# A change to a kernel

A Trainium2 kernel in raw Bass. Each change is traced through the code before it is run; then its result is given, and at the end why.

## The inputs

From the reference program:

~~~python
D_MODEL = 1024
BATCH = 1
SEQ = 256
DEPTH = 2
N_MIXERS = 2
SB_HEADS = 16
SB_HEAD_DIM = D_MODEL // SB_HEADS
SB_BLOCK = 128
RET_HEADS = 4
RET_QK_DIM = D_MODEL // RET_HEADS
RET_V_DIM = 2 * D_MODEL // RET_HEADS
RET_CHUNK = 128
ROPE_BASE = 10000.0
MLP_HIDDEN = 4 * D_MODEL
RMS_EPS = 1e-6
GN_EPS = 1e-6
N_SB_LAYERS = (DEPTH + N_MIXERS - 1) // N_MIXERS
N_RET_LAYERS = DEPTH // N_MIXERS
F32 = jnp.float32
N_A_LAYERS = DEPTH // 2
N_B_LAYERS = DEPTH - N_A_LAYERS
EPS = 1e-6
NEG_INF = -1e30
ROPE_THETA = 10000.0
GLA_HEADS = 4
GLA_DK = D_MODEL // (2 * GLA_HEADS)
GLA_DV = D_MODEL // GLA_HEADS
GLA_GATE_RANK = 16
GLA_TAU = 16.0
GLA_CHUNK = 64
GLA_IN = 2 * GLA_HEADS * GLA_DK + 2 * GLA_HEADS * GLA_DV + GLA_GATE_RANK
NSA_HEADS = 16
NSA_KV_HEADS = 4
NSA_GROUP = NSA_HEADS // NSA_KV_HEADS
NSA_HEAD_DIM = D_MODEL // NSA_HEADS
CMP_BLOCK = 32
CMP_STRIDE = 16
CMP_HIDDEN = 4 * NSA_HEAD_DIM
SEL_BLOCK = 64
SEL_TOPK = 16
WINDOW = 512
NSA_QCHUNK = 32
FFN_DIM = 2816
def setup_inputs(seed=0):
    out = dict(first_inputs(seed))
    for name, value in second_inputs(seed + 1).items():
        if name != "x":
            out[name + "_2"] = value
    return out
def setup_inputs(seed=0):
    import zlib
    import numpy as np
    out = dict(_drawn_inputs(seed))
    spreads = {}
    factors = {'norm_ffn_2': 3.129,
     'gla_norm_2': 4.837,
     'kv_norm_2': 8.0,
     'cmp_pe_k_2': 64.0,
     'cmp_pe_v_2': 64.0,
     'ffn_conv_b_2': 3.095,
     'norm_final_2': 8.678}
    for name, (base, spread) in spreads.items():
        noise = np.random.default_rng([zlib.crc32(name.encode()), seed]).standard_normal(out[name].shape)
        drawn = base * np.exp(spread * noise) if base else spread * noise
        out[name] = __import__('jax').numpy.asarray(drawn.astype(out[name].dtype))
    for name, factor in factors.items():
        out[name] = (out[name] * factor).astype(out[name].dtype)
    return out
~~~

## The kernel

This version passes the check below. Parts that the changes do not touch are left out, as marked.

~~~python
import numpy as np
import concourse.bass as bass
from concourse import mybir
F32 = mybir.dt.float32
F32R = mybir.dt.float32r
I32 = mybir.dt.int32
ALU = mybir.AluOpType
ACT = mybir.ActivationFunctionType
AX = mybir.AxisListType
T = 256
D = 1024
P = 128
# ... lines 13 to 22 left out
FFN_TILES = 2816 // P
FFN_C = FFN_TILES // 2
# ... lines 25 to 52 left out
G_FFN = (128, 179)
# ... lines 54 to 56 left out
def build(nc, ws, small, narrow, tables, decay, rows, x_in, out):
    from contextlib import ExitStack
    ctx = ExitStack()
    with ctx:
# ... lines 61 to 78 left out
        ps = ctx.enter_context(nc.psum_tensor("ps", [P, 8, 512], F32))
# ... lines 80 to 126 left out
                v = gl_x[:, 2 * p:2 * p + 2, :]
            else:
                n = T >> (l - 1)
                v = gl_t[:, 2 * p:2 * p + 2, T - 2 * n:T - n]
            return v.rearrange("p a (b c) -> p a b c", c=2)
        gl_low32, gl_w32 = gl_x[:, 0, :], region(14848, N_LOW)
        y_flat = y_hi[:, :, :].rearrange("p a t -> p (a t)")
        gl_w, gl_alpha, gl_low = y_flat[:, 0:N_LOW], y_flat[:, N_LOW:N_LOW + 512], y_lo[:, 0, :]
        ns_kd = region(0, 2, NSA_KV, T)
        ns_raw = region(2048, 2, NSA_KV, T)
        ns_s4 = [region(2048 + 768 * s, 2, 384) for s in range(3)] + [region(15104, 2, 384)]
        ns_slot = [0, 1, 2, 0, 1, 2, 0, 3, 1, 2, 0, 3, 1, 2, 0, 3]
        ns_s = [ns_s4[s] for s in ns_slot]
        ns_before = [max([j for j in range(it) if ns_slot[j] == ns_slot[it]], default=None) for it in range(16)]
        ns_kvs = region(4352, 2, 2, T)
        ns_x = region(5376, 2, 16, 60)
        ns_p = [region(4352 + 768 * s, 2, 384) for s in range(4)]
        ns_k, ns_t1 = region(7424, 2, 2, T), region(8448, 2, 2, T)
        ns_vbd = region(7424, 2, 8, 64)
        ns_cs, ns_cp = region(8448, TT, 16, CMP), region(8960, 4, P)
        ns_v = region(9472, TT, 512)
        ns_q, ns_qr = region(10496, KT, T), region(12544, KT, T)
        ns_t2 = [region(14592, 2, T), region(15616, 2, T)]
        ns_gt, ns_pre = region(15104, T), region(15104, 2, T)
        ns_h = region(15616, 4, 2, 64)
        ns_kc = region(16128, NSA_KV, 2 * CMP)
        ns_hv = region(16256, 2, 2, P)
        ns_gate = region(16768, TT, 48)
        ns_m, ns_l, ns_f = (region(16960 + 16 * j, 4, 2, 2) for j in range(3))
        ns_cm, ns_cl = region(16896, TT, 16), region(16928, TT, 16)
        ns_xf = x_both[:, :, :, :].rearrange("p a b t -> p (a b t)")
        ns_xhf, ns_xlf = ns_xf[:, 0:KT * T], ns_xf[:, KT * T:2 * KT * T]
        ns_xh, ns_xl = (x[:, 0:1920].rearrange("p (i l n) -> p i l n", i=2, n=60) for x in (ns_xhf, ns_xlf))
        ns_cmp_at = ps[:, 4:6, 384:512]
        ns_o = ps[:, 6:8, 384:512]
        ns_bank = (3, 0, 4, 5)
        loaded, rest_loaded, narrow_in = sem("small_loaded"), sem("small_rest_loaded"), sem("narrow_loaded")
        x_loaded = [[sem(f"x_loaded{t}{c}") for c in range(2)] for t in range(TT)]
        quarter_done, first_quarter = sem("quarter_of_stage_done"), sem("first_weights_quarter")
        tab_in, row_in = sem("tables_loaded"), sem("row_loaded")
        weights_in = [sem(f"weights_in{s}") for s in range(RAW)]
        hi_ready, lo_ready = sem("piece_hi"), sem("piece_lo")
        done = sem("piece_done")
        n_ready = sem("narrow_split")
        ss_ready, ms_ready, rstd_ready = sem("sumsq_ready"), sem("meansq_ready"), sem("rstd_ready")
        xs_ready, xt_done = [sem(f"xs_ready{c}") for c in range(2)], sem("norm_transposed")
        fold_ready, out_gained = sem("rstd_folded"), sem("output_gained")
        scale_done, scale_ready = sem("token_scale_spread"), sem("token_scale_ready")
        gains_ready, ones_ready = sem("gains_ready"), sem("ones_ready")
        xT_hi, xT_lo = sem("xT_hi"), sem("xT_lo")
        h_ready = sem("h_ready")
        pow_ready = sem("power_ready")
        act_step, dve_step = sem("act_step"), sem("dve_step")
        stored = sem("stored")
        def bank(u):
            return u if u < 2 else 4 + u % 4
        def pair_bank(u):
            return 2 * u if u < 2 else 4 + 2 * (u % 2)
        def xt_at(n, t, b):
            at = ((1, 2, 5, 6), (3, 4, 7, 8))[t][b] if n == 0 else 4 * t + b + 1
            return 8 * XT_OF[n] + at
        def turned_at(n, t, b):
            return xt_at(n, t, b) - 8 * (n in ("7b", 8))
        def plus(n, turn, each):
            return n if turn is None else turn * each + n
        class Hidden:
            def __init__(self, g0, chunks, dn, ahead, slots, closing):
                self.g0, self.chunks, self.dn, self.ahead, self.slots = g0, chunks, dn, ahead, slots
                self.closing = closing
            def up(self, c):
                return self.g0 + 2 * c + self.dn * max(c - self.ahead, 0)
            def down(self, c):
                return self.g0 + 2 * min(c + self.ahead + 1, self.chunks) + self.dn * c
            def tiles(self, c):
                n = 2 * self.dn
                return [n * (c % self.slots) + i for i in range(n)]
            def run(self, up, down):
                for c in range(self.chunks + self.ahead):
                    if c < self.chunks:
                        up(c)
                    if c >= self.ahead:
                        down(c - self.ahead)
        mlp_h = [Hidden(g, MLP_C, 2, 1, 2, 1) for g in G_MLP]
        ffn_h = [Hidden(g, FFN_C, 1, 3, 4, 2) for g in G_FFN]
        H_AT = [0, 4, 8, 12, 16, 18, 22, 26, 30, 34]
        XT_OF = {0: 0, 1: 1, 2: 2, 3: 3, 5: 4, 6: 5, 7: 6, "7b": 7, 8: 8}
        SCALE_OF = {0: 0, 2: 1, 5: 2, 6: 3, 7: 4, 8: 5}
        GAIN_OF = {0: 0, 1: 1, 2: 2, 3: 3, 5: 4, 6: 5, 7: 6, "7b": 7, 8: 8}
        sb_qk, ret_freed, gla_qk = sem("sb_qk"), sem("ret_freed"), sem("gla_qk")
        sb_v_in, ret_vg, gla_vr = sem("sb_values"), sem("ret_values_gates"), sem("gla_values_gates")
        gla_low_in, gla_alpha = sem("gla_low"), sem("gla_alpha")
        nsa_v_in, nsa_kv, nsa_raw_in = sem("nsa_values"), sem("nsa_kv_scaled"), sem("nsa_raw")
        nsa_gate_in, nsa_q_in, nsa_sin = sem("nsa_gates"), sem("nsa_q_scaled"), sem("nsa_sin_product")
        nsa_gate_scaled = sem("nsa_gates_scaled")
        sb_z = sem("sb_z")
        sb_kept, sb_taken = sem("sb_kept"), sem("sb_taken")
        sb_left_in = sem("sb_left")
        sb_weights = sem("sb_weights")
        sb_wmasked = sem("sb_wmasked")
        sb_turned, sb_turned_in = sem("sb_weights_transposed"), sem("sb_weights_transposed_copied")
        sb_out = sem("sb_out")
        sb_out_copied = sem("sb_out_copied")
        sb_out_hi = sem("sb_out_hi")
        ret_qk = sem("ret_qk")
        ret_scores = sem("ret_scores")
        ret_decayed = sem("ret_decayed")
        ret_parts_hi, ret_parts_lo = sem("ret_parts_hi"), sem("ret_parts_lo")
        ret_o = sem("ret_o")
        ret_o_free = sem("ret_o_free")
        ret_var = sem("ret_var")
        ret_rstd = sem("ret_rstd")
        ret_y = sem("ret_y")
        ret_transposed = sem("ret_transposed")
        ret_yT_hi = sem("ret_yT_hi")
        ret_yT_lo = sem("ret_yT_lo")
        gla_small_proj = sem("gla_small_proj")
        gla_logit = sem("gla_logit")
        gla_exp = sem("gla_exp")
        gla_log = sem("gla_log")
        gla_decay = sem("gla_decay")
        gla_level = [sem(f"gla_level{p}") for p in range(2)]
        gla_copied = [sem(f"gla_level_copied{p}") for p in range(2)]
        gla_queries = [sem(f"gla_queries{p}") for p in range(2)]
        gla_keys = [sem(f"gla_keys{p}") for p in range(2)]
        gla_totals = [sem(f"gla_totals{p}") for p in range(2)]
        gla_across_in = sem("gla_across")
        gla_o = sem("gla_o")
        gla_sumsq = sem("gla_sumsq")
        gla_meansq = sem("gla_meansq")
        gla_rstd = sem("gla_rstd")
        gla_y = sem("gla_y")
        gla_transposed = sem("gla_transposed")
        gla_yT_hi = sem("gla_yT_hi")
        gla_yT_lo = sem("gla_yT_lo")
        gla_gate = sem("gla_gate")
        gla_softplus = sem("gla_softplus")
        gla_tree_zero = sem("gla_tree_zero")
        nsa_blocks_f32 = sem("nsa_blocks_f32")
        nsa_blocks_hi = sem("nsa_blocks_hi")
        nsa_kd_other = sem("nsa_kd_other_half")
        nsa_pT_copied2 = sem("nsa_pT_copied2")
        nsa_swapped, nsa_gates_turned = sem("nsa_swapped"), sem("nsa_gates_turned")
        nsa_cos_product = sem("nsa_cos_product")
        nsa_cmp_scores_copied = sem("nsa_cmp_scores_copied")
        nsa_inner_hidden = sem("nsa_inner_hidden")
        nsa_small_proj = sem("nsa_small_proj")
        nsa_blocks = sem("nsa_blocks")
        nsa_hidden = sem("nsa_hidden")
        nsa_square = sem("nsa_square")
        nsa_inner = sem("nsa_inner")
        nsa_tanh = sem("nsa_tanh")
        nsa_gelu = sem("nsa_gelu")
        nsa_cmp_kv = sem("nsa_cmp_kv")
        nsa_kc = sem("nsa_kc")
        nsa_vbd = sem("nsa_vbd")
        nsa_roped = sem("nsa_roped")
        nsa_kd = sem("nsa_kd")
        nsa_cmp_scores = sem("nsa_cmp_scores")
        nsa_cmp_shifted = sem("nsa_cmp_shifted")
        nsa_cmp_exp = sem("nsa_cmp_exp")
        nsa_cmp_p = sem("nsa_cmp_p")
        nsa_cmp_pT = sem("nsa_cmp_pT")
        nsa_cmp_pT_copied = sem("nsa_cmp_pT_copied")
        nsa_scores = sem("nsa_scores")
        nsa_masked = sem("nsa_masked")
        nsa_max = sem("nsa_max")
        nsa_exp = sem("nsa_exp")
# ... lines 294 to 297 left out
        nsa_o = sem("nsa_o")
        nsa_oT_hi = sem("nsa_oT_hi")
        nsa_oT_lo = sem("nsa_oT_lo")
# ... lines 301 to 435 left out
        def _(pe):
# ... lines 437 to 893 left out
            hidden(6, ffn_h[0], ffn_s[0], ffn_s[1], 7)
# ... lines 895 to 902 left out
            pe.wait_ge(nsa_v_in, 2)
            pe.wait_ge(scale_ready, SCALE_OF[7] + 1)
            pe.wait_ge(tab_in, 80)
            swap = tab[:, C_SWAP:C_SWAP + P]
            mixed = (y_hi, y_lo)
            def ns_swap(i):
                if i < 2:
                    pe.wait_ge(nsa_kv, 3 + i)
                else:
                    pe.wait_ge(nsa_q_in, i - 1)
                b, src = (4 + i, ns_k[:, i, :, :]) if i < 2 else (i % 2, ns_q[:, 2 * (i - 2):2 * (i - 2) + 2, :])
                mm(ps[:, b, :], swap, src, start=True, stop=True).then_inc(nsa_swapped, 1)
            def ns_first(i, e, mid=None):
                g = G_NSA + 7 + 2 * i + e
                s = g % RING
                pe.wait_ge(nsa_blocks, i + 1)
                for l in range(8):
                    if l == 4 and mid is not None:
                        mid()
                    if l % 4 == 0:
                        split(g, l // 4)
                    w, x = l * 256, (16 * i + 8 * e + l) * 60
                    r = mm3(ps[0:60, 2 + i, 0:256], ns_xhf[:, x:x + 60], ns_xlf[:, x:x + 60],
                            w_hi[:, s, w:w + 256], w_lo[:, s, w:w + 256], e + l == 0, e * l == 7)
                r.then_inc(done, 1)
            def ns_hidden_t():
                for i in range(2):
                    pe.wait_ge(nsa_inner_hidden, i + 1)
                    for c in range(2):
                        r = nc.tensor.transpose(ps[:, 2 + i, 256 + c * 64:256 + c * 64 + 60],
                                                ns_pre[0:60, i, c * P:(c + 1) * P], ident[0:60, 0:60])
                    r.then_inc(nsa_hidden, 1)
            def ns_cmp_kv():
                pe.wait_ge(nsa_gelu, 3)
                for c in range(2):
                    r = mm(ps[:, 2, 384:448], sm[:, S_W2K + c * P:S_W2K + (c + 1) * P], ns_h[:, 2, c, :],
                           start=c == 0, stop=c == 1)
                r.then_inc(nsa_cmp_kv, 1)
                for g in range(2):
                    for c in range(2):
                        r = mm(ps[:, 3, 384 + g * 64:384 + (g + 1) * 64], ns_hv[:, g, c, :],
                               sm[:, S_W2V + c * 64:S_W2V + (c + 1) * 64], start=c == 0, stop=c == 1)
                r.then_inc(nsa_cmp_kv, 1)
            def ns_cmp_qk(c):
                pe.wait_ge(nsa_kc, 1)
                pe.wait_ge(nsa_vbd, 2)
                pe.wait_ge(nsa_q_in, 2 * c + 2)
                pe.wait_ge(nsa_max, 5 + c)
                for t in range(TT):
                    for j in range(4):
                        pr, at = 4 * c + j, j * 2 * CMP
                        r = mm(ns_cmp_at[:, t, at:at + 2 * CMP], ns_q[:, pr, t * P:(t + 1) * P], ns_kc[:, pr // 2, :],
                               start=True, stop=True, skip_group_check=True)
                r.then_inc(nsa_cmp_scores, 1)
            def ns_cmp_t(c):
                pe.wait_ge(nsa_cmp_p, c + 1)
                pe.wait_ge(nsa_max, 6 + 4 * c)
                for t in range(TT):
                    r = nc.tensor.transpose(ns_cmp_at[:, t, :], ns_cs[:, t, 8 * c:8 * c + 8, :], ident)
                r.then_inc(nsa_cmp_pT, 1)
            def ns_qk(it):
                pr, br = it // 2, it % 2
                if it < 2:
                    pe.wait_ge(nsa_kd_other, it + 1)
                    pe.wait_ge(nsa_sin, 2)
                if it >= 5:
                    pe.wait_ge(nsa_cmp_scores_copied, 1 if it < 6 else 2)
                if it >= 6:
                    pe.wait_ge(nsa_cmp_pT_copied, 1 if it < 10 else 2)
                pe.wait_ge(nsa_roped, pr // 2 + 1)
                if it:
                    pe.wait_ge(nsa_max, it)
                for t in range(TT):
                    for i in range(2):
                        v = slice(64 * i, 64 * i + 64)
                        r = mm(ps[:, 4 + i, P * t:P * (2 * t + 1)], ns_qr[v, pr, t * P:(t + 1) * P],
                               ns_kd[v, br, pr // 2, 0:P * (t + 1)], start=t == 0, stop=True, skip_group_check=True)
                r.then_inc(nsa_scores, 1)
            def ns_t(it):
                pe.wait_ge(nsa_p, it + 1)
                if it:
                    pe.wait_ge(nsa_pT_copied, it)
                    pe.wait_ge(nsa_pT_copied2, it)
                if it >= 4:
                    pe.wait_ge(nsa_oT_lo, max(it // 2, 2))
                for i in range(2):
                    for j in range(3):
                        r = nc.tensor.transpose(ps[:, 6 + i, j * P:(j + 1) * P],
                                                ns_s[it][:, i, j * P:(j + 1) * P], ident)
                r.then_inc(nsa_pT, 1)
            def ns_pv(pr):
                pe.wait_ge(nsa_pT_copied, max(2 * pr + 2, 4))
                pe.wait_ge(nsa_pT_copied2, max(2 * pr + 2, 4))
                pe.wait_ge(nsa_cmp_pT_copied, pr // 4 + 1)
                if pr:
                    pe.wait_ge(nsa_oT_lo, pr)
                for t in range(TT):
                    mm(ns_o[:, t, :], ns_vbd[:, pr // 4, 2 * (pr % 4):2 * (pr % 4) + 2, :], ns_cp[:, 2 * (pr // 4) + t, :],
                       start=True, stop=False, skip_group_check=True)
                for br in range(2):
                    v = ns_v[:, :, br * 256 + (pr // 2) * 64:br * 256 + (pr // 2) * 64 + 64]
                    for n, (t, s) in enumerate(((0, 0), (1, 0), (1, 1))):
                        for i in range(2):
                            r = mm(ps[64 * i:64 * i + 64, 6 + t, 384:512], v[:, s, :],
                                   ns_p[(2 * pr + br) % 4][:, i, n * P:(n + 1) * P], start=False,
                                   stop=br == 1 and s == t, skip_group_check=True)
                r.then_inc(nsa_o, 1)
            filled = [0]
            def ns_fill(halves=2):
                for _ in range(halves):
                    n = filled[0]
                    filled[0] += 1
                    i, k, t, j = (n // 8, n // 4 % 2, n // 2 % 2, n % 4) if n < 16 else (2, n // 2 % 2, 0, n % 2)
                    if n == 0:
                        pe.wait_ge(nsa_sin, 6)
                    if (k, n) in ((0, 8 * i), (1, 8 * i + 4), (1, 18)):
                        pe.wait_ge(nsa_oT_lo, 2 * i + k + 1)
                        split(G_NSA + 14 + i, k)
                    g, c, v = G_NSA + 14 + i, k * D + (j % 2) * 512, slice(t * P, (t + 1) * P)
                    r = mm3(ps[:, j, :], x_hi[:, 2 * i + k, v], x_lo[:, 2 * i + k, v],
                            w_hi[:, g % RING, c:c + 512], w_lo[:, g % RING, c:c + 512], i + k == 0, False)
                    if n in (7, 15):
                        r.then_inc(done, 1)
            pe.wait_ge(nsa_kv, 2)
            transposed(G_NSA + 6, 0, first="7b", src=mixed, mid=lambda: (ns_swap(0), ns_swap(1)))
            pe.wait_ge(n_ready, 2)
            for k in range(KT):
                w = n_both[:, 96 * k:96 * (k + 1)]
                mm(ps[0:96, 1, 0:T], w, y_hi[:, k, :], start=k == 0, stop=False, skip_group_check=True)
                r = mm(ps[0:96, 1, 0:T], w, y_lo[:, k, :], start=False, stop=k == KT - 1, skip_group_check=True)
            r.then_inc(nsa_small_proj, 1)
            ns_swap(2)
            ns_first(0, 0)
            pe.wait_ge(nsa_gate_scaled, 1)
            for t in range(TT):
                r = mm(ps[:, 1, T + t * 64:T + t * 64 + 48], ns_gt[0:96, t * P:(t + 1) * P],
                       tab[0:96, C_PAIR:C_PAIR + 48], start=True, stop=True, skip_group_check=True)
            r.then_inc(nsa_gates_turned, 1)
            ns_qk(0)
            ns_first(0, 1)
            ns_qk(1)
            ns_first(1, 0)
            ns_t(0)
            ns_qk(2)
            ns_first(1, 1)
            ns_t(1)
            ns_qk(3)
            pe.wait_ge(nsa_gate_in, 1)
            transposed(G_NSA + 11, 1, src=mixed, mid=lambda: (ns_hidden_t(), ns_t(2)))
            ns_t(3)
            ns_swap(3)
            transposed(G_NSA + 12, 0, src=mixed, mid=lambda: (ns_cmp_kv(), ns_qk(4)))
            ns_cmp_qk(0)
            ns_swap(4)
            ns_qk(5)
            pe.wait_ge(nsa_roped, 2)
            transposed(G_NSA + 13, 1, src=mixed, late=lambda: ns_cmp_t(0))
            ns_pv(0)
            ns_swap(5)
            ns_cmp_qk(1)
            ns_pv(1)
            ns_qk(6)
            ns_fill(1)
            ns_qk(7)
            ns_fill(1)
            for pr in range(2, 8):
                ns_t(2 * pr)
                if pr == 2:
# ... lines 1071 to 1083 left out
            pe.wait_ge(nsa_oT_lo, 7)
            close([(G_NSA + 16, (4, 5)), (G_NSA + 17, (6, 7))], 8, {(1, 1): (nsa_oT_lo, 8)}, src=(x_hi, x_lo), begun=1)
            hidden(8, ffn_h[1], ffn_s[0], ffn_s[1], None, FFN_TILES)
        @block.scalar
        def _(act):
# ... lines 1089 to 1165 left out
            def ffn(n):
                freed, ready, base, tap, conv_done, sl, pr, hh, low, scaled_in = ffn_s
                at = n * FFN_TILES
                st = ffn_h[n]
# ... lines 1170 to 1411 left out
            norm(7, G_FFN[0] + 31, G_FFN[0] + 32)
# ... lines 1413 to 1556 left out
        def _(dve):
# ... lines 1558 to 1676 left out
            def ffn(n):
                freed, ready, base, tap, conv_done, sl, pr, hh, low, scaled_in = ffn_s
                at = n * FFN_TILES
                st = ffn_h[n]
# ... lines 1681 to 2003 left out
            residual(7, G_FFN[0] + 32, 7, between=late)
            norm(7, G_FFN[0] + 31, G_FFN[0] + 32)
# ... lines 2006 to 2108 left out
            def ns_lo(pr):
                dve.wait_ge(nsa_oT_hi, pr + 1)
                V.tensor_tensor(x_lo[:, pr, :].rearrange("p (t n) -> p t n", n=P), ns_o,
                                x_hi[:, pr, :].bitcast(F32).rearrange("p (t n) -> p t n", n=P), ALU.subtract)\
                 .then_inc(nsa_oT_lo, 1)
# ... lines 2114 to 2225 left out
            residuals[0] += 1
            g = G_FFN[1] + 32
            dve.wait_ge(row_in, 48)
            residual_part(9, g, 0, 0)
            out_gain(0, 0)
            residual_part(9, g, 0, 1)
            out_gain(0, 1)
            out_mean_square(0, 0)
            out_mean_square(0, 1)
            residual_part(9, g, 1, 0)
            out_gain(1, 0)
            out_scale(0)
            out_mean_square(1, 0)
            residual_part(9, g, 1, 1)
            out_gain(1, 1)
            out_mean_square(1, 1)
            out_scale(1)
def constants():
    f = np.float32
    c = np.zeros((4, P, TAB), f)
    decay = np.zeros((P, DECAY), f)
    i = np.arange(P)
    for at in (0, T):
        c[0, :, C_DEAD + at:C_DEAD + at + P] = i[None, :] >= i[:, None]
    pos = np.arange(T, dtype=f)
    inv = (f(1.0) / (f(10000.0) ** np.linspace(0.0, 1.0, P, dtype=f))).astype(f)
    ang = (inv[:, None] * pos[None, :]).astype(f)
    c[1, :, C_COS:C_COS + T], c[1, :, C_SIN:C_SIN + T] = np.cos(ang), np.sin(ang)
    lg = np.log1p(-np.exp2(-5.0 - np.arange(RET_HEADS)))
    for hd in range(RET_HEADS):
        for n, (s0, t0, w) in enumerate(((0, 0, T), (P, P, P))):
            rel = (t0 + np.arange(w))[None, :] - (s0 + i)[:, None]
            dec = np.where(rel >= 0, np.exp(lg[hd] * np.maximum(rel, 0)), 0.0) * 256 ** -0.5
            decay[:, 384 * hd + n * T:384 * hd + n * T + w] = dec
    c[2, :, C_LEVEL:C_LEVEL + P] = np.eye(P)
    for l in range(1, 8):
        m = 1 << l
        same = i[:, None] // m == i[None, :] // m
        c[2, :, C_LEVEL + l * P:C_LEVEL + (l + 1) * P] = same & (i[:, None] % m < m // 2) & (i[None, :] % m >= m // 2)
    inv = (f(10000.0) ** (-np.arange(32, dtype=f) / f(32))).astype(f)
    ang = (inv[i % 32][:, None] * pos[None, :]).astype(f)
    c[3, :, C_RCOS:C_RCOS + T] = np.cos(ang)
    c[3, :, C_RSIN:C_RSIN + T] = np.sin(ang) * np.where(i % 64 < 32, -1.0, 1.0)[:, None]
    partner = np.where(i % 64 < 32, i + 32, i - 32)
    c[3, partner, C_SWAP + i] = 1.0
    causal = np.where(i[None, :] <= i[:, None], 0.0, NEG)
    c[3, :, C_CAUSAL:C_CAUSAL + P] = causal
    c[3, :, C_CAUSAL + T:C_CAUSAL + 384] = causal
    n = np.arange(CMP)
    for t in range(TT):
        ok = (n[None, :] * 16 + 31 <= (t * P + i)[:, None]) & (n[None, :] < CMP - 1)
        c[3, :, C_CADD + t * CMP:C_CADD + (t + 1) * CMP] = np.where(ok, 0.0, NEG)
        c[3, :, C_CMUL + t * CMP:C_CMUL + (t + 1) * CMP] = ok
    c[3, :, C_BD:C_BD + 8] = 0.5 * (i[:, None] // CMP == np.arange(8)[None, :])
    c[3, 0:96, C_PAIR:C_PAIR + 48] = np.tile(np.eye(48), (2, 1))
    return c, decay
def kernel(**inputs):
    import concourse.bacc as bacc
    from concourse.bass_utils import run_bass_kernel_spmd
    a = {k: np.asarray(v) for k, v in inputs.items()}
    ws = []
    def cols(w, c):
        ws.append(w[:, c].reshape(KT, P, 256).transpose(1, 0, 2).reshape(P, PIECE))
    def both(w, c0):
        for r in (0, 512):
            ws.append(w[r:r + 512, c0:c0 + 512].reshape(4, P, 512).transpose(1, 0, 2).reshape(P, PIECE))
    def rows_(w, r):
        ws.append(w[r:r + 256].reshape(2, P, D).transpose(1, 0, 2).reshape(P, PIECE))
    def hidden(up, down, chunks, dn, ahead):
        for c in range(chunks + ahead):
            if c < chunks:
                for ix in up(c):
                    cols(*ix)
            if c >= ahead:
                for i in range(dn):
                    rows_(down, 256 * (dn * (c - ahead) + i))
    def mlp(n):
        w = a["w_mlp_up"][n]
        hidden(lambda c: [(w, slice(512 * c + 256 * i, 512 * c + 256 * (i + 1))) for i in range(2)],
               a["w_mlp_down"][n], MLP_C, 2, 1)
    def ffn(n):
        w, f = a["ffn_w_up_2"][n], FFN_TILES * P
        hidden(lambda c: [(w, np.concatenate([s * f + u * P + np.arange(P) for s in range(2)]))
                          for u in (2 * c, 2 * c + 1)], a["ffn_w_down_2"][n], FFN_C, 1, 3)
    def mixer(w, n_cols, n_both, out, first=0):
        for j in range(first):
            both(w, 256 * n_cols + 512 * j)
        for j in range(n_cols):
            cols(w, slice(256 * j, 256 * (j + 1)))
        for j in range(first, n_both):
            both(w, 256 * n_cols + 512 * j)
        for r in range(0, out.shape[0], 256):
            rows_(out, r)
    w = a["w_sb_in"][0]
    both(w, 2 * D)
    for u in range(4):
        if u == 3:
            both(w, 2 * D + 512)
        for c in (0, D):
            cols(w, slice(c + 256 * u, c + 256 * (u + 1)))
    for r in range(0, D, 256):
        rows_(a["w_sb_out"][0], r)
    mlp(0)
    mixer(a["w_ret_in"][0], 8, 8, a["w_ret_out"][0], first=1)
    mlp(1)
    w = a["gla_w_in_2"][0]
    both(w, D)
    for u in range(2):
        for c in (0, 512):
            cols(w, slice(c + 256 * u, c + 256 * (u + 1)))
    for c in (2 * D, D + 512, 2 * D + 512):
        both(w, c)
    for r in range(0, D, 256):
        rows_(a["gla_w_o_2"][0], r)
    ffn(0)
    kv, win = a["nsa_w_kv_2"], a["nsa_w_in_2"][0]
    both(np.concatenate([kv[:, 256 * 3:256 * 4], kv[:, 256 * 5:256 * 6]], 1), 0)
    for j in (0, 1, 2, 4):
        cols(kv, slice(256 * j, 256 * (j + 1)))
    cols(win, slice(0, 256))
    for w in (a["cmp_k_w1_2"], a["cmp_v_w1_2"]):
        for r in (0, 1024):
            ws.append(w[r:r + 1024].reshape(8, P, 256).transpose(1, 0, 2).reshape(P, PIECE))
    for j in range(1, 4):
        cols(win, slice(256 * j, 256 * (j + 1)))
    for r in range(0, D, 256):
        rows_(a["nsa_w_o_2"][0], r)
    ffn(1)
    ws = np.stack(ws)
    assert len(ws) == G_END
    small = np.zeros((P, S_TOTAL), np.float32)
    for g, v in enumerate((a["g_mix"][0], a["g_mlp"][0], a["g_mix"][1], a["g_mlp"][1], a["norm_mix_2"][0],
                           a["norm_ffn_2"][0], a["kv_norm_2"], a["norm_mix_2"][1], a["norm_ffn_2"][1],
                           a["g_final"])):
        small[:, S_GAIN + g * KT:S_GAIN + (g + 1) * KT] = v.reshape(KT, P).T
    for n in range(2):
        taps = np.concatenate([a["ffn_conv_w_2"][n], a["ffn_conv_b_2"][n][None]], 0)
        v = taps.reshape(4, 2, FFN_TILES, P).transpose(3, 2, 0, 1).reshape(P, FFN_TILES * 8)
        small[:, S_CONV + n * FFN_TILES * 8:S_CONV + (n + 1) * FFN_TILES * 8] = v
    small[:, S_BALPHA:S_BALPHA + 4] = a["gla_b_alpha_2"][0].reshape(4, P).T
    w2 = a["cmp_k_w2_2"].reshape(2, P, 64).transpose(1, 0, 2)
    small[:, S_W2K:S_W2V] = np.concatenate([w2, w2], 2).reshape(P, -1)
    small[:, S_W2V:S_PE] = a["cmp_v_w2_2"].reshape(2, P, 64).transpose(1, 0, 2).reshape(P, -1)
    small[:, S_PE:S_PE + 16] = a["cmp_pe_k_2"].reshape(16, P).T
    small[:, S_PE + 16:S_PE + 32] = a["cmp_pe_v_2"].reshape(16, P).T
    for r in range(0, P, 32):
        small[r:r + 16, S_ALPHA:S_ALPHA + 512] = a["gla_w_alpha_up_2"][0]
    small[:, S_ID:S_ID + P] = np.eye(P)
    low = np.zeros((P, KT, P), np.float32)
    for c in range(0, P, 32):
        low[:, :, c:c + 16] = a["gla_w_in_2"][0][:, 3072:3088].reshape(KT, P, 16).transpose(1, 0, 2)
    gates = win[:, D:D + 48].reshape(KT, P, 48).transpose(1, 0, 2)
    narrow = np.concatenate([low.reshape(P, -1), np.concatenate([gates, gates], 2).reshape(P, -1)], 1)
    rows = np.stack([a["g_final"], a["gla_norm_2"][0].reshape(D), a["norm_final_2"]])
    tables, decay = constants()
    arrays = {"ws": ws, "small": small, "narrow": narrow, "tables": tables, "decay": decay, "rows": rows,
              "x": np.ascontiguousarray(a["x"][0])}
    nc = bacc.Bacc("TRN2", target_bir_lowering=False, num_devices=1)
    aps = {k: nc.dram_tensor(k, v.shape, mybir.dt.from_np(v.dtype), kind="ExternalInput").ap()
           for k, v in arrays.items()}
    out = nc.dram_tensor("out", (T, D), F32, kind="ExternalOutput").ap()
    build(nc, aps["ws"], aps["small"], aps["narrow"], aps["tables"], aps["decay"], aps["rows"], aps["x"], out)
    r = run_bass_kernel_spmd(nc, [arrays], core_ids=[0])
    return r.results[0]["out"].reshape(1, T, D)
~~~

## The check

Each version is built for the chip and then run in the instruction-level simulator with its race detector on. The run must end, and the outputs must be finite and agree with the reference within bounds. A version can fail by a data race, a semaphore race, a deadlock, NaN or inf, wrong values, a read of memory that it has not written, or a refusal by the build. The simulator fills memory that was never written with NaN and refuses most reads of bytes that still belong to an earlier tile. The race detector takes semaphore waits and drains, with what follows from them, as order. Queue order serves between TensorE's matmuls and transposes, except in the row-tile case below; on another engine it does not order a compute instruction's write after an earlier compute instruction's read, whatever the distance. It also counts as data races, when nothing orders them, two engines on one PSUM bank and 32-partition quadrant, reads included; two matmuls from different row tiles of one tiling mode into one bank and quadrant; and two Pool instructions in which different Q7 cores both read or both write the same 16 partitions, the cores being counted from each operand's start partition. A wait on an engine's compute instruction covers its earlier compute instructions. Most reads of SBUF or PSUM bytes last written under another tensor's name are refused, padding included.

## Change 1, to the kernel above

~~~diff
--- before.py
+++ after.py
@@ -983,8 +983,6 @@
                 if it:
                     pe.wait_ge(nsa_pT_copied, it)
                     pe.wait_ge(nsa_pT_copied2, it)
-                if it >= 4:
-                    pe.wait_ge(nsa_oT_lo, max(it // 2, 2))
                 for i in range(2):
                     for j in range(3):
                         r = nc.tensor.transpose(ps[:, 6 + i, j * P:(j + 1) * P],
~~~

### Trace

1. The single hunk is in `ns_t(it)`. It deletes `if it >= 4: pe.wait_ge(nsa_oT_lo, max(it // 2, 2))`. The instructions affected are the six transposes into `ps[:, 6 + i, j * P:(j + 1) * P]`, which are PSUM banks 6 and 7, columns 0 to 383, all 128 partitions. No shape, index, increment or buffer changes.

2. What the wait covered. `ns_lo(pr)` on the Vector engine waits `nsa_oT_hi >= pr + 1`, reads `ns_o = ps[:, 6:8, 384:512]`, writes `x_lo[:, pr, :]`, and increments `nsa_oT_lo`. So `nsa_oT_lo >= n` means pairs 0 to n-1 have left banks 6 and 7, and the producer of `nsa_oT_hi` has finished with them too. The old values were: it=4 gives 2, it=5 gives 2, it=6 gives 3, it=7 gives 3, it=8 gives 4, it=14 gives 7.

3. Do the bytes overlap? Columns 0 to 383 and 384 to 511 are disjoint, so no value is overwritten. The Trainium skill's PSUM page says a TensorE write and another engine's access to one bank and quadrant at the same time collide even at disjoint columns. Both accesses cover all four quadrants of banks 6 and 7, so an order is needed.

4. First trips. For it=0 to 3 the deleted lines never ran. `ns_t(3)` comes before `ns_pv(0)`, so no output of a pair is yet being read. These trips are unchanged.

5. Trip it=4. The PE order is `ns_pv(0)`, `transposed(...)`-free code `ns_swap(5)`, `ns_cmp_qk(1)`, `ns_pv(1)`, `ns_qk(6)`, `ns_fill(1)`, `ns_qk(7)`, `ns_fill(1)`, `ns_t(4)`. `ns_pv(1)` waits `nsa_oT_lo >= 1`. `ns_fill` with n=0 waits `nsa_sin >= 6` and `nsa_oT_lo >= 1`; n=1 waits for nothing. The value 2, meaning `ns_lo(1)` is finished, is demanded nowhere on PE before `ns_t(4)`.

6. Could another wait imply it? `ns_t(4)` keeps `nsa_p >= 5`, `nsa_pT_copied >= 4` and `nsa_pT_copied2 >= 4`. The copies numbered 4 belong to `ns_t(3)`, and `ns_pv(0)` already required 4, so they precede pair 1's result. `nsa_p >= 5` concerns iteration 4, whose scores `ns_qk(4)` issued long before `ns_pv(1)`. `ns_qk(7)` waits `nsa_max >= 7`, the maximum for iteration 6, whose scores follow `ns_pv(1)`; if the Vector queue held `ns_lo(1)` before that maximum, this trip would be covered. The Vector body order is left out, so that stays open.

7. Middle trip it=6. `ns_t(6)` opens the pr=3 pass, after `ns_pv(2)`. `ns_pv(2)` waits `nsa_oT_lo >= 2`; the old wait needed 3. Do the fills give 3? They wait 2 at n=4, 3 at n=8, 4 at n=12, 5 at n=16 and 6 at n=18. Two are used before the loop, leaving eighteen for six passes; the calls themselves are in the omitted lines, so their exact places are unknown. An even three per pass would reach n=4 in pass 2, and n=8 only in pass 4, so they would not supply 3 before `ns_t(6)`.

8. Trip it=7 and odd trips. `ns_t(2pr+1)` needed only the same value as `ns_t(2pr)`. It could lose cover only if the even one does; `ns_pv(pr)` still waits `pr` before reusing `ns_o`, so the accumulation itself keeps its own order.

9. Last trips. it=14 needed 7. `ns_pv(6)` waits 6, and the largest fill wait is 6. The explicit `pe.wait_ge(nsa_oT_lo, 7)` stands after the loop, beyond `ns_t(14)`. Hence the printed PE stream gives no order between `ns_lo(6)` and `ns_t(14)`, unless the Vector engine's `ns_lo(6)` is ordered before the producer of `nsa_p` 15. With scores and softmax running ahead (`ns_qk(7)` before `ns_t(4)`), that is doubtful.

10. Deadlock and values. Removing a wait adds no cycle. Data columns stay disjoint, transposes and `ns_o` matmuls are both TensorE in queue order, and `ns_s` and `ns_p` slot reuse keeps its own waits. PE transposes here are fp32-sized data, into columns no open accumulation needs: each `ns_pv` opens and closes its group within one call.

11. Forecast. `ns_t(2pr)` follows `ns_pv(pr-1)` while the two evacuations of pair `pr-1` still read banks 6 and 7, and only the omitted engine order could close this. An unordered PSUM bank access is the likeliest first failure; a pass remains possible if softmax signals follow `ns_lo`.

Verdict before the run: it fails with a data race (chance of passing: 23 in 100).

### Result

The version failed with a data race.

~~~text
PsumBankConflict: PSUM bank conflict (core 0): Activation READ(ps) and the earlier PE WRITE(ps) both use PSUM bank 6, partitions 0-31, and nothing orders them: the earlier instruction is PE instruction #5955 and engine Activation is only synchronized with PE instructions through #5950.
Prior Instruction I-7215 :  PE Matmult out=[dt.float32@ps_set+3328:[[4096, 128], [1, 128]]] in=[dt.float32@sm_set+80:[[1492, 128], [1, 128]], dt.float32@arena_set+2304:[[17408, 128], [1, 128]]] start_tensor_calc=True stop_tensor_calc=True is_transpose=True tile_size=(128, 128) tile_position=(0, 0) 
Current Instruction I-10499 : ACT Activation wait:S[nsa_o]>=3 out=[dt.float32r@x_both_set+1024:[[4096, 128], [1, 256]]] in=[dt.float32@ps_set+3456:[[4096, 128], [512, 2], [1, 128]], 0, 1, 0] func=ActivationFunctionType.Copy  update:S[nsa_oT_hi]++1
~~~

## Why change 1 failed

Another version passed the same check. Against the failing version:

~~~diff
--- before.py
+++ after.py
@@ -207,7 +207,7 @@
                     if c >= self.ahead:
                         down(c - self.ahead)
         mlp_h = [Hidden(g, MLP_C, 2, 1, 2, 1) for g in G_MLP]
-        ffn_h = [Hidden(g, FFN_C, 1, 3, 4, 2) for g in G_FFN]
+        ffn_h = [Hidden(g, FFN_C, 1, 2, 4, 2) for g in G_FFN]
         H_AT = [0, 4, 8, 12, 16, 18, 22, 26, 30, 34]
         XT_OF = {0: 0, 1: 1, 2: 2, 3: 3, 5: 4, 6: 5, 7: 6, "7b": 7, 8: 8}
         SCALE_OF = {0: 0, 2: 1, 5: 2, 6: 3, 7: 4, 8: 5}
@@ -983,6 +983,8 @@
                 if it:
                     pe.wait_ge(nsa_pT_copied, it)
                     pe.wait_ge(nsa_pT_copied2, it)
+                if it >= 4:
+                    pe.wait_ge(nsa_oT_lo, max(it // 2, 2))
                 for i in range(2):
                     for j in range(3):
                         r = nc.tensor.transpose(ps[:, 6 + i, j * P:(j + 1) * P],
@@ -2304,7 +2306,7 @@
     def ffn(n):
         w, f = a["ffn_w_up_2"][n], FFN_TILES * P
         hidden(lambda c: [(w, np.concatenate([s * f + u * P + np.arange(P) for s in range(2)]))
-                          for u in (2 * c, 2 * c + 1)], a["ffn_w_down_2"][n], FFN_C, 1, 3)
+                          for u in (2 * c, 2 * c + 1)], a["ffn_w_down_2"][n], FFN_C, 1, 2)
     def mixer(w, n_cols, n_both, out, first=0):
         for j in range(first):
             both(w, 256 * n_cols + 512 * j)
~~~

The deleted lines, `if it >= 4:` and `pe.wait_ge(nsa_oT_lo, max(it // 2, 2))`, held `ns_t` until the previous pair had been read out of banks 6 and 7.

The ACT copy waits for `S[nsa_o]>=3`, so it reads pair 2's output. It starts at 3456 = 6·512 + 384, bank 6. The PE transpose writes from 3328 = 6·512 + 256, bank 6 with j=2, and reads `arena_set+2304` = 2048 + 256. That is slot 0, used by it = 0, 3, 6, 10 and 14, so the pair is very likely `ns_t(6)` against pair 2's copy.

`nsa_o` orders ACT only after `ns_pv(2)`, up to PE #5950. Transpose #5955 comes later, and without the wait nothing holds it behind the read. The columns differ, but the bank and quadrant are shared.

At it=6 the restored wait demands `nsa_oT_lo >= 3`. `ns_lo(2)` increments it after waiting for `nsa_oT_hi`, so both the ACT and Vector reads have ended. The second hunk is therefore a real cure.

The deciding rule is in the message and in the Trainium skill's PSUM page. That page says a chip does not arbitrate: an overlap raises `PSUM_COLLISION` and readers mostly get wrong data. Whether they overlap depends on timing, not run on a chip.

The trace in hindsight. The forecast was right. Step 3 decided it, by putting disjoint columns of one bank under the collision rule; step 7 reached the trip the message very likely shows, needing 3 where `ns_pv(2)` gives 2.

The fill waits recount to 1, 2, 3, 4, 5 and 6 at n = 0, 4, 8, 12, 16 and 18.

Step 7's three fills per pass, and the total of eighteen left, rested on left-out lines. Steps 6 and 9 left the Vector order open. The result settles that no hidden order covers the reported trip. The detector did not report it=4 first, so other waits likely covered it; it=14 was not reached. The trace centred on `ns_lo`, while the reported reader is the ACT copy before it, which step 2 included.

To carry over. When a wait before a TensorE write to PSUM is removed, look for every other engine still reading or writing the same bank and quadrant, even at disjoint columns, and find for each trip remaining waits or drains from which it follows that this access has ended.
